# A change to a kernel

A Trainium2 kernel in raw Bass. Each change is traced through the code before it is run; then its result is given, and at the end why.

## The inputs

From the reference program:

~~~python
D_MODEL = 1024
BATCH = 1
SEQ = 512
DEPTH = 2
GRID_W = 64
CTX_LEN = 256
HEAD_DIM = 64
ROPE_THETA = 10000.0
EPS = 1e-6
Q_BLOCK = 128
A_Q_HEADS = 8
A_KV_HEADS = 2
A_WIDTH = A_Q_HEADS * HEAD_DIM
A_KV_WIDTH = A_KV_HEADS * HEAD_DIM
B_WIDTH = D_MODEL // 2
B_WINDOWS = (2, 4, 8, 16)
B_GROUPS = len(B_WINDOWS)
B_GROUP_W = B_WIDTH // B_GROUPS
EVEN_IN = A_WIDTH + 2 * A_KV_WIDTH + B_WIDTH
EVEN_MIX = A_WIDTH + B_WIDTH
C_Q_HEADS = 16
C_KV_HEADS = 4
C_WIDTH = C_Q_HEADS * HEAD_DIM
C_KV_WIDTH = C_KV_HEADS * HEAD_DIM
ODD_IN = C_WIDTH + 2 * C_KV_WIDTH
WINDOW = 128
N_SIDE = WINDOW // Q_BLOCK
BAND_BLOCKS = 2 * N_SIDE + 1
BAND_LEN = BAND_BLOCKS * Q_BLOCK
FFN_HIDDEN = int(math.ceil(8 * D_MODEL / 3 / 256)) * 256
N_EVEN = (DEPTH + 1) // 2
N_ODD = DEPTH // 2
NORM_EPS = 1e-6
A_HEADS = 8
A_NOPE = 64
A_ROPE = 32
A_KV_RANK = 128
A_V_DIM = 64
A_SCALE = (A_NOPE + A_ROPE) ** -0.5
IDX_HEADS = 8
IDX_DIM = 64
TOPK_MAX = 256
B_HEADS = 4
B_QK_DIM = 64
C_HEADS = 16
def setup_inputs(seed=0):
    out = dict(first_inputs(seed))
    for name, value in second_inputs(seed + 1).items():
        if name != "x":
            out[name + "_2"] = value
    return out
def setup_inputs(seed=0):
    import zlib
    import numpy as np
    out = dict(_drawn_inputs(seed))
    spreads = {}
    factors = {'g_pre_mix': 2.685,
     'we_q_gain': 8.0,
     'we_k_gain': 8.0,
     'wo_sink': 64.0,
     'norm_mix_2': 6.447,
     'norm_ffn_2': 6.014,
     'norm_final_2': 8.096,
     'ev_kv_gain_2': 8.0,
     'ev_lambda_2': 7.579,
     'ev_subln_2': 8.0,
     'od_cmp_pe_2': 4.639}
    for name, (base, spread) in spreads.items():
        noise = np.random.default_rng([zlib.crc32(name.encode()), seed]).standard_normal(out[name].shape)
        drawn = base * np.exp(spread * noise) if base else spread * noise
        out[name] = __import__('jax').numpy.asarray(drawn.astype(out[name].dtype))
    for name, factor in factors.items():
        out[name] = (out[name] * factor).astype(out[name].dtype)
    return out
~~~

## The kernel

This version passes the check below. Parts that the changes do not touch are left out, as marked.

~~~python
import math
from contextlib import ExitStack, contextmanager
import numpy as np
import concourse.bass as bass
from concourse import mybir
F32 = mybir.dt.float32
F32R = mybir.dt.float32r
BF16 = mybir.dt.bfloat16
ALU = mybir.AluOpType
ACT = mybir.ActivationFunctionType
AX = mybir.AxisListType
P = 128
D = 1024
DC = D // P
SEQ = 512
CTX = 256
TOK = SEQ + CTX
# ... lines 18 to 29 left out
X_ONLY = [(0, SEQ)]
X_CTX = [(0, SEQ), (SEQ, TOK)]
FFN_CHUNKS = [(0, 8), (8, 16), (16, 22)]
# ... lines 33 to 40 left out
    def __init__(self, eng, sem):
        self.eng, self.sem, self.n, self.i, self.per, self.base = eng, sem, 0, None, 0, 0
# ... lines 43 to 48 left out
    def link(self, ins):
        self.eng.wait_ge(self.sem, self.mark(ins))
# ... lines 51 to 65 left out
        self.sems = {}
# ... lines 67 to 90 left out
    def at(self, name, shape, dt, offset):
        return self.nc.alloc_sbuf_tensor_at(name, shape, dt, offset=self.base0 + offset)
# ... lines 93 to 95 left out
    def __init__(self, kit):
        self.kit = kit
        self.prev = self.next = None
        kit.stages.append(self)
    def sync(self, sp):
        pass
    def tensor(self, pe):
        pass
    def vector(self, dve, chain):
        pass
    def scalar(self, act, chain):
        pass
    def gpsimd(self, pool, chain):
        pass
# ... lines 110 to 117 left out
    def gpsimd(self, pool, chain):
        k = self.kit
        ahead = {"w_lo_ready": 2, "slab_mm": 2, "psum_free0": 1, "psum_free1": 1, "o_free": 2}
        for name in k.counted:
            pool.sem_inc(k.sems[name], 1 + ahead.get(name, 0))
class Pre:
    def __init__(self, kit, cols, shift, groups, hi, lo, twice=False):
        self.kit, self.cols, self.shift, self.groups, self.hi, self.lo, self.twice = kit, cols, shift, groups, hi, lo, twice
        self.T = groups[-1][1]
        self.shift_at = (SEQ, TOK + 2) if twice else (self.T,)
        self.b = {n: kit.reserve(n, c) for n, c in (("pre_hi", DC), ("pre_lo", DC), ("mean_ready", 1), ("r_ready", 1))}
# ... lines 129 to 139 left out
            dve.wait_ge(self.kit.sems["pre_hi"], self.b["pre_hi"] + 1)
            for at in self.shift_at:
                dve.tensor_tensor(self.lo[:, :, at:at + 2], src if n == 2 else src.to_broadcast([P, DC, 2]), self.hi[:, :, at:at + 2].bitcast(F32), ALU.subtract)
    def columns(self, t0, t1):
        return slice(t0 + 2, t1 + 2) if self.twice and t0 >= SEQ else slice(t0, t1)
    def act_hi(self, act, c, m=None):
        k = self.kit
        at = slice(c, c + 1) if isinstance(c, int) else bass.ds(c, 1)
        for j, (t0, t1) in enumerate(self.groups):
            ins = act.activation(self.hi[:, at, self.columns(t0, t1)], k.x[:, at, t0:t1], ACT.Identity, bias=0.0, scale=self.cols[:, j, at])
        ins.then_inc(k.sems["pre_hi"], 1)
    def dve_lo(self, dve, c):
        k = self.kit
        at = slice(c, c + 1) if isinstance(c, int) else bass.ds(c, 1)
        dve.wait_ge(k.sems["pre_hi"], c + (self.b["pre_hi"] + 1))
        for j, (t0, t1) in enumerate(self.groups):
            ins = dve.scalar_tensor_tensor(self.lo[:, at, self.columns(t0, t1)], k.x[:, at, t0:t1], self.cols[:, j, at], self.hi[:, at, self.columns(t0, t1)].bitcast(F32), ALU.mult, ALU.subtract)
        ins.then_inc(k.sems["pre_lo"], 1)
    def act_factor(self, act, chain):
        k, T = self.kit, self.T
        act.wait_ge(k.sems["mean_ready"], self.b["mean_ready"] + 1)
        inverse_root(act, chain, k, k.n_r[:, :T], flat(k.ps[:, 4:6])[:, :T]).then_inc(k.sems["r_ready"], 1)
class Modulation(Stage):
    TILES = 16
# ... lines 164 to 170 left out
        self.pre = Pre(kit, kit.scale_mix[:, 0], kit.shift_mix[:, 0], X_CTX, kit.h_hi, kit.h_lo)
    def sync(self, sp):
        k = self.kit
        def chunk(c):
            sp.dma_start(k.mod_ring[:, c], self.w[c]).then_inc(k.sems[f"mod_in{c}"], 16)
        for dst, src in self.cols_in:
            sp.dma_start(dst, src).then_inc(k.sems["cols_in"], 16)
        chunk(0)
        for dst, src in self.x_in:
# ... lines 180 to 182 left out
        for dst, src in self.consts_in:
# ... lines 184 to 187 left out
        for dst, src in self.rest_in:
# ... lines 189 to 195 left out
    def gpsimd(self, pool, chain):
        k = self.kit
        pool.memset(k.silu_c[:], 0.0).then_inc(k.sems["silu_0"], 1)
        self.next.first_low(pool)
# ... lines 200 to 256 left out
    part = ("shift_mix", "scale_mix", "gate_mix", "shift_ffn", "scale_ffn", "gate_ffn").index(name)
    gain = (None, 0, 1, None, 2, 3)[part]
    dst = (k.shift_mix, k.scale_mix, k.gate_mix, k.shift_ffn, k.scale_ffn, k.gate_ffn)[part]
# ... lines 260 to 269 left out
    def __init__(self, kit, w, first, count, per, groups, parts, gated=False):
        self.kit, self.w, self.first, self.per, self.groups, self.parts = kit, w, first, per, groups, parts
        self.turns, self.ops = count // per, per * len(groups)
        self.double = not gated
        self.b_done = kit.reserve("mrow_done", self.turns)
# ... lines 275 to 283 left out
        act.wait_ge(k.sems["mrow_done"], self.b_done + (m if not self.double else max(m - 1, 0) if isinstance(m, int) else m - 1))
# ... lines 285 to 300 left out
        dve.sem_inc(k.sems["mrow_done"], 1)
    def finish(self, dve, chain):
        k = self.kit
        at = slice(self.first, self.first + self.turns * self.per)
# ... lines 305 to 307 left out
        for l, name, groups in self.parts:
# ... lines 309 to 319 left out
def means(pe, k, bank, squares, T, start=True, stop=True):
    for g, (t0, t1) in enumerate(((0, SEQ), (SEQ, T))[:1 + (T > SEQ)]):
        ins = pe.matmul(k.ps[:, bank + g, 0:t1 - t0], k.ones[:], squares[:, t0:t1], start=start, stop=stop, skip_group_check=True)
    return ins
def inverse_root(act, chain, k, out, mean):
    chain.link(act.activation(out, mean, ACT.Ln, bias=k.eps[:, 0:1]))
    return act.activation(out, out, ACT.Exp, scale=-0.5)
class Gate(Stage):
    def __init__(self, kit, groups, cols, norm_cols, shift, hi, lo, twice=False):
        super().__init__(kit)
        self.groups, self.cols, self.T = groups, cols, groups[-1][1]
        kit.stages[-2].feed(self)
        self.b = {n: kit.reserve(n, c) for n, c in (("y_mean", 1), ("y_rstd", 1), ("gate_t", DC), ("gate_x", DC), ("sq_ready", DC), ("sq_used", DC - 1))}
        self.pre = Pre(kit, norm_cols, shift, groups, hi, lo, twice)
    def pe_squares(self, pe, c):
        k = self.kit
        pe.wait_ge(k.sems["sq_ready"], self.b["sq_ready"] + c + 1)
        means(pe, k, 4, k.n_sq[:, c % 2], self.T, c == 0, c == DC - 1).then_inc(k.sems["sq_used"] if c < DC - 1 else k.sems["mean_ready"], 1)
    def scalar(self, act, chain):
        k, T, b = self.kit, self.T, self.b
        act.wait_ge(k.sems["y_mean"], b["y_mean"] + 1)
        r = flat(k.ps[:, 6:8])[:, :T]
        inverse_root(act, chain, k, r, r).then_inc(k.sems["y_rstd"], 1)
        self.pre.act_shift(act, chain)
        for c in range(DC):
            act.wait_ge(k.sems["gate_x"], b["gate_x"] + c + 1)
# ... lines 346 to 348 left out
                act.wait_ge(k.sems["sq_used"], b["sq_used"] + c - 1)
            act.activation(k.n_sq[:, c % 2, :T], k.x[:, c, :T], ACT.Square, scale=D ** -0.5).then_inc(k.sems["sq_ready"], 1)
# ... lines 351 to 354 left out
        k, T, b = self.kit, self.T, self.b
        r = flat(k.ps[:, 6:8])
        dve.wait_ge(k.sems["y_rstd"], b["y_rstd"] + 1)
# ... lines 358 to 360 left out
            ins.then_inc(k.sems["gate_t"], 1)
# ... lines 362 to 365 left out
            dve.wait_ge(k.sems["gate_t"], b["gate_t"] + c + 1)
            dve.tensor_tensor(k.x[:, c, :T], k.x[:, c, :T], k.n_t[:, c % 2, :T], ALU.add).then_inc(k.sems["gate_x"], 1)
        self.pre.dve_lo(dve, DC - 1)
class Norm(Stage):
    def __init__(self, kit, src, cols, dst):
        super().__init__(kit)
        self.src, self.cols, self.dst, self.T = src, cols, dst, SEQ
        kit.stages[-2].feed(self)
        self.b = {n: kit.reserve(n, 1) for n in ("y_mean", "y_rstd")}
    def scalar(self, act, chain):
        k, r = self.kit, flat(self.kit.ps[:, 6:8])[:, :self.T]
        act.wait_ge(k.sems["y_mean"], self.b["y_mean"] + 1)
        inverse_root(act, chain, k, r, r).then_inc(k.sems["y_rstd"], 1)
    def vector(self, dve, chain):
        k, b, T = self.kit, self.b, self.T
        r = flat(k.ps[:, 6:8])
        dve.wait_ge(k.sems["y_rstd"], b["y_rstd"] + 1)
        for c in range(DC):
            dve.scalar_tensor_tensor(self.dst[:, c], self.src[:, c, 0:T], self.cols[:, 0, c:c + 1], r[:, 0:T], ALU.mult, ALU.mult)
class Linear(Stage):
    def __init__(self, kit, w, hi, lo, groups, mode, dst=None, segs=None, rows=None, norm=None, post=None, tiles=None, close=False, latent=()):
        super().__init__(kit)
        self.rows, self.norm, self.post = rows, norm, post
        self.step = 1 if close else 2
        self.few_rows = rows is not None and mode != "gated" and rows.turns < w.shape[0]
        self.order, self.beside, self.latent, self.to = tiles, None, latent, None
        self.feeds = False
        self.w, self.hi, self.lo, self.mode, self.dst = w, hi, lo, mode, dst
        self.tokens = groups
        self.M, self.KT, self.T = w.shape[0], w.shape[2] // P, groups[-1][1]
        self.shifted = norm is not None and norm.shift is not None
        self.halves = self.shifted and self.T == SEQ
        self.groups = [(0, SEQ // 2), (SEQ // 2, SEQ + 2)] if self.halves else ([(0, SEQ), (SEQ + 2, TOK + 4)] if norm.twice else [(0, SEQ), (SEQ, TOK + 2)]) if self.shifted else groups
        self.segs = segs or [(0, self.M, 1.0)]
        M = self.M
# ... lines 401 to 404 left out
        self.b_mm = kit.reserve("slab_mm", M)
# ... lines 406 to 416 left out
        self.beside = beside
        self.b_out = self.kit.reserve("tile_out", self.M)
    def main(self, s):
        k = self.kit
        return k.ps[:, 2 * s:2 * s + 2, 0:SEQ // 2] if self.halves else flat(k.ps[:, self.step * s:self.step * s + self.step])[:, :self.T]
    def like(self, ap):
        return ap[:, :self.T].rearrange("p (a b) -> p a b", a=2) if self.halves else ap[:, :self.T]
    def columns(self, m):
        return [(0, SEQ // 2), (SEQ // 2, SEQ + 2)] if m in self.latent else self.groups
    def shift_sums(self, s):
        return self.kit.ps[:, 2 * s + 1, SEQ // 2:SEQ // 2 + 2]
    def feed(self, to=None):
        self.feeds, self.to = True, to
        self.b_out, self.b_sq, self.b_sum = (self.kit.reserve(n, self.M - int(n == "sq_used" and to is not None)) for n in ("tile_out", "sq_ready", "sq_used"))
    def square(self, act, m, e):
        k, T = self.kit, self.T
        act.activation(k.f_sq[:, e % 2, :T].unsqueeze(1), self.tile(m), ACT.Square, scale=D ** -0.5).then_inc(k.sems["sq_ready"], 1)
    def tile(self, m):
        m = self.order[m] if self.order else m
        return self.dst[:, bass.ds(m, 1) if not isinstance(m, int) else slice(m, m + 1), :self.T]
    def slot(self, e):
        return (self.n0 + e) % 2
    def slabs(self, eng, body, m0=0, m1=None):
# ... lines 440 to 465 left out
    def high(self, act, m, i, e):
        k, s = self.kit, self.slot(e)
        act.wait_ge(k.sems[f"raw_in{s}"], self.turn(i, e) * 16 + 16)
        act.wait_ge(k.sems["slab_mm"], m + (self.b_mm - 1))
        act.activation(k.w_hi[:, s, 0:self.KT * P], k.w_raw[:, s, 0:self.KT * P], ACT.Copy).then_inc(k.sems["w_hi_ready"], 1)
# ... lines 471 to 473 left out
    def empty(self, eng, scale, m, e, last=False):
# ... lines 475 to 478 left out
        if self.norm:
            r = k.n_r[:, :T].unsqueeze(1)
            if self.latent and m in self.latent:
                tokens, two = X_ONLY, lambda ap: ap.rearrange("p (a b) -> p a b", a=2)
# ... lines 483 to 486 left out
            if self.shifted:
# ... lines 488 to 492 left out
                if self.beside:
                    ins.then_inc(k.sems["tile_out"], 1)
            elif self.beside:
                ins.then_inc(k.sems["tile_out"], 1)
                eng.wait_ge(k.sems["tile_out"], m + (self.b_out + 1))
                eng.sem_inc(k.sems[f"psum_free{s}"], 1)
            else:
                ins.then_inc(k.sems[f"psum_free{s}"], 1)
# ... lines 501 to 507 left out
        if not self.feeds:
            ins.then_inc(k.sems[f"psum_free{s}"], 1)
            return
        ins.then_inc(k.sems["tile_out"], 1)
        eng.wait_ge(k.sems["tile_out"], m + (self.b_out + 1))
        eng.sem_inc(k.sems[f"psum_free{s}"], 1)
# ... lines 514 to 517 left out
        eng.wait_ge(k.sems["sq_ready"], m + (self.b_sq + 1))
        eng.tensor_tensor(k.n_acc[:, :T], k.n_acc[:, :T], k.f_sq[:, e % 2, :T], ALU.add).then_inc(k.sems["sq_used"], 1)
        eng.wait_ge(k.sems["sq_used"], m + (self.b_sum + 1))
    def scalar(self, act, chain):
# ... lines 522 to 529 left out
        elif self.feeds:
            def split(m, e):
                act.wait_ge(k.sems["tile_out"], m + (self.b_out + 1))
# ... lines 533 to 543 left out
            for e in range(2):
# ... lines 545 to 547 left out
                if self.next:
                    self.next.high(act, e, 0, e)
                if isinstance(self.to, Gate) and e == 0:
                    self.to.next.high(act, 0, 0, 0)
            if self.post:
                self.post.act_factor(act, chain)
# ... lines 554 to 560 stand in the diff
                if self.beside:
                    self.beside.scalar(act, chain, m)
            self.slabs(act, body, 2)
            if self.beside:
                for m in range(self.M, self.M + 4):
                    self.beside.scalar(act, chain, m)
        if self.next:
            self.next.first_high(act)
    def gate(self, act, chain):
        k = self.kit
        pairs, T = self.M // 2, self.T
        act.preload_act_table_set("silu_and_others")
        def silu(p, i):
            act.wait_ge(k.sems["gate_in"], p + (self.b_gate + 1))
            for j, (t0, t1) in enumerate(self.tokens if self.shifted else [(0, T)]):
# ... lines 576 to 582 stand in the diff
                self.rows.load(act, i, i, 0)
            silu(i, i)
            self.high(act, i * 2 + 3, i, 3)
            self.high(act, i * 2 + 4, i, 4)
# ... lines 587 to 593 left out
    def low(self, pool, m, i, e):
        k, s = self.kit, self.slot(e)
        pool.wait_ge(k.sems["w_hi_ready"], m + (self.b_hi + 1))
        ins = pool.tensor_tensor(k.w_lo[:, s, 0:self.KT * P], k.w_raw[:, s, 0:self.KT * P], k.w_hi[:, s, 0:self.KT * P].bitcast(F32), ALU.subtract)
        ins.then_inc(k.sems["w_lo_ready"], 1)
    def first_low(self, pool):
        self.low(pool, 0, 0, 0)
        self.low(pool, 1, 0, 1)
    def gpsimd(self, pool, chain):
        if not self.prev:
            self.first_low(pool)
        def body(m, i, e):
            self.low(pool, m, i, e)
            if self.beside:
                self.beside.gpsimd(pool, m)
        self.slabs(pool, body, 2)
        if self.beside:
            for m in range(self.M, self.M + 2):
                self.beside.gpsimd(pool, m)
        if self.next:
# ... lines 614 to 644 stand in the diff
            means(pe, k, 6, k.n_acc, self.T, stop=False)
            pe.wait_ge(k.sems["sq_ready"], self.b_sq + self.M)
            means(pe, k, 6, k.f_sq[:, (self.M - 1) % 2], self.T, start=False).then_inc(k.sems["y_mean"], 1)
    def products(self, pe):
        k = self.kit
        def tile(m, i, e, parts=None, wait=lambda part, c: None):
            s = self.slot(e)
            pe.wait_ge(k.sems["w_hi_ready"], m + (self.b_hi + 1))
            pe.wait_ge(k.sems[f"psum_free{s}"], self.turn(i, e) + 2)
            parts = parts or [(part, c) for part in range(3) for c in range(self.KT)]
            for g, (t0, t1) in enumerate(self.columns(m) if self.latent else self.groups):
                low = g > 0
                for n, (part, c) in enumerate(parts):
                    w, h = ((k.w_hi, self.hi), (k.w_hi, self.lo), (k.w_lo, self.hi))[part]
                    if part == 2 and not low:
                        pe.wait_ge(k.sems["w_lo_ready"], m + (self.b_lo + 1))
                        low = True
# ... lines 662 to 665 left out
            ins.then_inc(k.sems["slab_mm"], 1)
# ... lines 667 to 671 left out
        a, K = self.prev, self.KT
        if isinstance(a, Split):
# ... lines 674 to 678 left out
            order = [c for c in range(K) if c not in a.chunks] + a.chunks
            tile(0, 0, 0, [(part, c) for part in (0, 2, 1) for c in order], wait)
            self.slabs(pe, tile, 1)
# ... lines 682 to 687 stand in the diff
                order += [hi_in(c), (0, 0, c), (0, 2, c), (1, 0, c), (1, 2, c)]
                if isinstance(a, Gate):
                    order.append(lambda c=c: a.pe_squares(pe, c))
                order += [lo_in(c), (0, 1, c), (1, 1, c)]
            self.two(pe, order)
            self.slabs(pe, tile, 2)
            return
        if a and a.post:
            def sums():
                pe.wait_ge(k.sems["sq_used"], a.b_sum + a.M)
                means(pe, k, 4, k.n_acc, self.T).then_inc(k.sems["mean_ready"], 1)
            first, last = range(K // 2), range(K // 2, K)
            order = [x for c in first for x in (hi_in(c), (0, 0, c), (0, 2, c), lo_in(c), (0, 1, c))]
# ... lines 701 to 706 left out
        if a and a.mode == "gated":
            made = lambda n: (lambda: pe.wait_ge(k.sems["act_ready"], a.b_act + n))
            order = [made(K - 1)] + [(0, part, c) for part in range(3) for c in range(K - 1)]
# ... lines 710 to 715 left out
    def vector(self, dve, chain):
        k, T = self.kit, self.T
        if self.norm:
            dve.wait_ge(k.sems["r_ready"], self.norm.b["r_ready"] + 1)
        if self.mode == "gated":
            r = self.like(k.n_r)
            gate, up = self.slot(0), self.slot(1)
            tokens = self.tokens if self.shifted else [(0, T)]
            with chain.loop(self.M // 2, 4 + (2 if self.shifted else 0)) as p:
                dve.wait_ge(k.sems["slab_mm"], p * 2 + (self.b_mm + 1))
# ... lines 726 to 728 left out
                dve.sem_inc(k.sems[f"psum_free{gate}"], 1)
                dve.sem_inc(k.sems["gate_in"], 1)
                dve.wait_ge(k.sems["slab_mm"], p * 2 + (self.b_mm + 2))
                if self.shifted:
                    chain.mark(dve.tensor_copy(k.b_col[:, 1, :], self.shift_sums(up)))
                    chain.link(dve.tensor_tensor(self.like(k.f_t), self.main(up), r, ALU.mult))
                    dve.sem_inc(k.sems[f"psum_free{up}"], 1)
# ... lines 736 to 739 left out
                else:
                    chain.link(dve.tensor_tensor(self.like(k.f_t), self.main(up), r, ALU.mult))
                    dve.sem_inc(k.sems[f"psum_free{up}"], 1)
# ... lines 743 to 747 left out
                dve.tensor_tensor(k.act_lo[:, at, :T], k.f_t[:, :T].unsqueeze(1), k.act_hi[:, at, :T].bitcast(F32), ALU.subtract).then_inc(k.sems["act_ready"], 1)
# ... lines 749 to 755 left out
        for m0, m1, scale in self.segs:
# ... lines 757 to 764 left out
            if self.to:
# ... lines 766 to 768 left out
                if self.rows and not self.few_rows:
                    self.rows.sums(dve, self.M - 1, self.M // 2 - 1, 1)
                continue
            self.slabs(dve, body, m0, m1)
        if self.beside:
            for m in range(self.M, self.M + 2):
# ... lines 775 to 780 stand in the diff
        self.t, self.m0, self.n, self.rot, self.table = t, m0, m1 - m0, rot, table
        self.hi, self.lo, self.lo0, self.T = hi, lo, lo0, T
        self.b_mm = kit.reserve("rot_mm", self.n)
# ... lines 784 to 787 left out
    def turns(self, eng, body, chain=None, per=0):
# ... lines 789 to 795 left out
    def at(self, m, first=None):
        first = self.m0 if first is None else first
        return bass.ds(m + first, 1) if not isinstance(m, int) else slice(first + m, first + m + 1)
# ... lines 799 to 801 left out
    def tensor(self, pe):
        k = self.kit
        def body(m, e):
            self.before(pe, "rot_sum", self.b_a, m, 2)
            pe.matmul(k.ps[:, e % 2, :], self.rot, self.t[:, self.at(m), 0:SEQ], start=True, stop=True).then_inc(k.sems["rot_mm"], 1)
        self.turns(pe, body)
    def gpsimd(self, pool, chain):
        k = self.kit
        def body(m, e):
            self.before(pool, "rot_sum", self.b_a, m, 2)
            pool.tensor_tensor(k.rot_c[:, e % 2, :].unsqueeze(1), self.t[:, self.at(m), 0:SEQ], self.table[:, 0, :].unsqueeze(1), ALU.mult).then_inc(k.sems["rot_cos"], 1)
        self.turns(pool, body)
    def scalar(self, act, chain):
# ... lines 815 to 817 left out
        def body(m, e):
# ... lines 819 to 822 left out
            act.activation(self.hi[:, self.at(m), 0:T], k.rot_q[:, e % 2, 0:T].unsqueeze(1), ACT.Copy).then_inc(k.sems["rot_hi"], 1)
        self.turns(act, body, chain if T > SEQ else None, 1)
    def vector(self, dve, chain):
        k, T = self.kit, self.T
        def low(m, e):
            dve.wait_ge(k.sems["rot_hi"], m + (self.b_h + 1))
            dve.tensor_tensor(self.lo[:, self.at(m, self.lo0), 0:T], k.rot_q[:, e % 2, 0:T].unsqueeze(1), self.hi[:, self.at(m), 0:T].bitcast(F32),
                              ALU.subtract).then_inc(k.sems["rot_done"], 1)
        def body(m, e):
            dve.wait_ge(k.sems["rot_mm"], m + (self.b_mm + 1))
# ... lines 833 to 835 left out
            if self.lo is None:
                dve.tensor_tensor(self.t[:, self.at(m), 0:SEQ], k.rot_s[:].unsqueeze(1), k.rot_c[:, e % 2, :].unsqueeze(1), ALU.add).then_inc(k.sems["rot_sum"], 1)
            else:
                self.before(dve, "rot_done", self.b_d, m, 2)
                dve.tensor_tensor(k.rot_q[:, e % 2, 0:SEQ], k.rot_s[:], k.rot_c[:, e % 2, :], ALU.add).then_inc(k.sems["rot_sum"], 1)
# ... lines 841 to 865 left out
    def at(self, s):
        for n, tile in enumerate(self.tiles):
            if tile["slab"] == s:
                return n
        return None
    def count(self, name, n):
        return self.kit.sems[name], self.b[name] + n
# ... lines 873 to 929 left out
    def __init__(self, kit, linear, rot, table, rot_c, tiles, first_v, v_tok):
        super().__init__(kit, linear, rot, table, rot_c, tiles)
        self.first_v, self.v_tok = first_v, v_tok
        self.b_turned, self.b_tok = kit.reserve("v_turned", 4), kit.reserve("v_tok_in", 4)
# ... lines 934 to 1177 left out
    def gpsimd(self, pool, m):
        pass
    def vector(self, dve, chain, m):
        pass
# ... lines 1182 to 1200 left out
    def count(self, name, n):
        return self.kit.sems[name], self.b[name] + n
    def rest(self):
        return self.kit.sems["rest_in"], 16 * len(self.first.rest_in)
    def tile(self, n):
        return self.linear.tile(n)[:, 0, :]
    def at(self, n):
        return self.linear.order[n]
# ... lines 1209 to 1342 left out
    def tile(self, m):
        return self.linear.tile(m)[:, 0, :]
# ... lines 1345 to 1424 left out
    def gpsimd(self, pool, m):
        if m == 2:
            pool.wait_ge(self.kit.sems["side_in"], self.loaded)
        super().gpsimd(pool, m)
# ... lines 1429 to 1742 left out
    def count(self, name, n):
        return self.kit.sems[name], self.b[name] + n
    def slot(self, p):
        return self.kit.ps[:, 2 * (p % 2):2 * (p % 2) + 2, 0:(p % QT + 1) * P]
# ... lines 1747 to 1848 left out
    def gpsimd(self, pool, chain):
        if not self.adds:
            return
        for b in range(self.B):
            pool.wait_ge(*self.count("part_ready", b + 1))
            self.adds(pool, b).then_inc(self.kit.sems["part_used"], 1)
class PadKeys(Stage):
    def __init__(self, kit, jobs):
        super().__init__(kit)
        self.jobs = jobs
    def scalar(self, act, chain):
        for dst, hi, lo in self.jobs:
            for a, b in ((0, 0), (1, 1), (0, 1)):
                act.activation(dst[64 * b:64 * b + 64, a, 0, :], hi[64 * a:64 * a + 64], ACT.Copy)
    def vector(self, dve, chain):
        for dst, hi, lo in self.jobs:
            for a, b in ((0, 0), (1, 1), (0, 1)):
                dve.tensor_copy(dst[64 * b:64 * b + 64, a, 1, :], lo[64 * a:64 * a + 64])
    def gpsimd(self, pool, chain):
        for dst, hi, lo in self.jobs:
            for part, src in enumerate((hi, lo)):
                pool.tensor_copy(dst[0:64, 1, part, :], src[64:128])
# ... lines 1871 to 1878 left out
    def scalar(self, act, chain):
        for dst, src in self.loads:
            act.dma_start(dst, src).then_inc(self.kit.sems["side_in"], 16)
        if self.wait:
            act.wait_ge(self.kit.sems["side_in"], self.b + 16 * len(self.loads))
class Scale(Stage):
    def __init__(self, kit, steps):
        super().__init__(kit)
        self.steps = steps
    def vector(self, dve, chain):
        self.steps(dve, chain)
# ... lines 1890 to 1959 left out
def window_means(k, u, loads):
    def part(pool, chain, g, n):
# ... lines 1962 to 1970 left out
        src, step, at = 0, 1, 0
        while step < w:
# ... lines 1973 to 1975 left out
            src, step, at = dst, step * 2, at + 1
# ... lines 1977 to 1980 left out
class Split(Stage):
# ... lines 1982 to 1998 left out
    def gpsimd(self, pool, chain):
        if self.next:
            self.next.first_low(pool)
    def vector(self, dve, chain):
        k, S = self.kit, self.kit.sems
        for n, (src, hi, lo) in enumerate(self.tiles):
            dve.wait_ge(S["split_hi"], self.b + n + 1)
            dve.tensor_tensor(lo, k.split_t[:, n % 2, :] if self.in_place else src, hi.bitcast(F32), ALU.subtract).then_inc(S["split_lo"], 1)
class Store(Stage):
    def __init__(self, kit, out, src):
        super().__init__(kit)
        self.out, self.src = out, src
        kit.sem("stored")
    def scalar(self, act, chain):
        act.dma_start(self.out, self.src).then_inc(self.kit.sems["stored"], 16)
        act.wait_ge(self.kit.sems["stored"], 16)
class Step(Stage):
    def __init__(self, kit, act_part):
        super().__init__(kit)
        self.act_part = act_part
    def scalar(self, act, chain):
        self.act_part(act, chain)
def memory(kit):
    H, A, Y, TMP, W, C = 24576, 73984, 123136, 147712, 160000, 184576
# ... lines 2023 to 2035 left out
    k.f_sq = at("f_sq", [P, 2, TOK], F32, TMP)
    k.n_acc = at("n_acc", [P, TOK], F32, TMP + 6144)
    k.w_raw = at("w_raw", [P, 2, KMAX * P], F32, W)
    k.w_hi = at("w_hi", [P, 2, KMAX * P], F32R, W + 8192)
    k.w_lo = at("w_lo", [P, 2, KMAX * P], F32R, W + 16384)
# ... lines 2041 to 2048 stand in the diff
    k.pt6 = at("pt6", [P, 2, 2, 6, 256], F32, H + 6144)
    k.pt4 = at("pt4", [P, 2, 2, 4, 256], F32, H + 6144)
# ... lines 2051 to 2148 left out
def split_out(k, h, chunk, cols, scale=None):
    T, (h_hi, h_lo) = cols, h
    s = scale if scale is not None else 1.0
    def high(act, psum):
        return act.activation(h_hi[:, chunk, T[0]:T[1]], psum, ACT.Copy, scale=s)
    def low(dve, psum):
        hi = h_hi[:, chunk, T[0]:T[1]].bitcast(F32)
        if scale is None:
            return dve.tensor_tensor(h_lo[:, chunk, T[0]:T[1]], psum, hi, ALU.subtract)
        return dve.scalar_tensor_tensor(h_lo[:, chunk, T[0]:T[1]], psum, scale, hi, ALU.mult, ALU.subtract)
    return high, low
def plan(k, d):
# ... lines 2161 to 2165 left out
    rest = [
        (k.c_x[:], d["c_x"]), (k.c_c[:], d["c_c"]), (k.masks_f[:], d["masks"]),
        (k.gains2[:], d["gains2"]), (k.table[:, 0], d["table_axial"]), (k.rot_a[:], d["rot_a"]), (k.rot_b[:], d["rot_b"]),
        (k.block2[:], d["block2"]), (k.cmp_valid[:], d["cmp_valid"]),
        (k.qk_gain[:, 0:2], d["qk_gain"]), (k.pool_scale[:], d["pool_scale"]), (k.sink[:], d["sink"]),
        (k.kv_gain[:], d["kv_gain"]), (k.subln[:, 0:1], d["subln"]), (k.lam[:], d["lam"]), (k.pe[:], d["pe"]), (k.w2[:], d["w2"])]
# ... lines 2172 to 2183 stand in the diff
        return [(a, 2 * n + i, i, True) for i in range(2) for a in range(2)]
    def queries(hi, lo, tile, lo_tile, col0=0, width=256):
        def of(j, n):
            c = slice(col0 + width * n, col0 + width * n + width)
            return hi[:, ds(j, tile), c], lo[:, ds(j, lo_tile), c]
# ... lines 2189 to 2196 left out
    def pair_pv(v, terms, pt, units):
        def pv(pe, o, j, n):
            made = [lambda i=i, a=a: pe.matmul(o[64 * a:64 * a + 64, 256 + i * P:256 + (i + 1) * P],
# ... lines 2200 to 2216 left out
    def v_batches(src, dst, tiles, col):
        made = []
# ... lines 2219 to 2240 left out
    def pool_job(g):
# ... lines 2242 to 2244 left out
        high, low = split_out(k, (k.h_hi, k.h_lo), 4 + g, (0, TOK), k.pool_scale[:, g:g + 1])
# ... lines 2246 to 2285 left out
               None, no_marks, times_spread(lambda j, n, grp=grp: k.o_t1[:, ds(j, 4 * grp), 256 * n:256 * n + 256]), k.pt6, spread=True, sink=sinks,
               queries=queries(k.qkv_hi, k.lo_1, 4 * grp, 4 * grp), meanwhile=second_keys if grp == 0 else None)
# ... lines 2288 to 2297 stand in the diff
    LatentBeside(k, ev_in, k.rot_b[:], k.table[:, 0], k.rot_c2,
                 [{"slab": s} for s in (0, 2, 3, 4, 5)] + [{"slab": s, **small_rope} for s in (7, 12, 13)]
# ... lines 2300 to 2320 left out
    def latent_out(dve, o, b):
        first = 4 + 4 * turns2[b // 2][0] + 2 * turns2[b // 2][1]
# ... lines 2323 to 2351 left out
    pre = Pre(k, k.gains2[:, 2], None, X_ONLY, *k.hb)
# ... lines 2353 to 2367 left out
    def gated(dve, chain, rinv, probs, turn, qi):
        kind, grp, j = turns3[turn]
        first = (8 * grp + j) * 3 + kind + 1
# ... lines 2371 to 2390 left out
    pre = Pre(k, k.gains2[:, 3], None, X_ONLY, *k.hb)
# ... lines 2392 to 2395 left out
def uv_job(k, c, w_in):
# ... lines 2397 to 2401 left out
    high, low = split_out(k, k.ha, c, (0, SEQ))
    return mms, lambda dve, chain, ps: low(dve, ps[:, 0, :]), lambda act, ps: high(act, ps[:, 0, :])
def build(nc, d):
    with ExitStack() as ctx:
# ... lines 2406 to 2422 left out
        def _(sp):
# ... lines 2424 to 2426 left out
        def _(pe):
# ... lines 2428 to 2431 left out
        def _(act):
# ... lines 2433 to 2437 left out
        def _(dve):
# ... lines 2439 to 2443 left out
        def _(pool):
# ... lines 2445 to 2448 left out
def slabs(w, cols=None, rows=None):
# ... lines 2450 to 2455 left out
def columns(v):
    v = v.reshape(v.shape[:-1] + (v.shape[-1] // P, P))
    return np.ascontiguousarray(np.moveaxis(v, -1, 0))
# ... lines 2459 to 2569 left out
~~~

## The check

Each version is built for the chip and then run in the instruction-level simulator with its race detector on. The run must end, and the outputs must be finite and agree with the reference within bounds. A version can fail by a data race, a semaphore race, a deadlock, NaN or inf, wrong values, a read of memory that it has not written, or a refusal by the build. The simulator fills memory that was never written with NaN and refuses most reads of bytes that still belong to an earlier tile.

## Change 1, to the kernel above

~~~diff
--- before.py
+++ after.py
@@ -554,7 +554,7 @@
             return
         else:
             def body(m, i, e):
-                if not (isinstance(self.prev, Gate) and isinstance(m, int) and m == 2):
+                if not (isinstance(self.prev, (Gate, SecondPart)) and isinstance(m, int) and m == 2):
                     self.high(act, m, i, e)
                 if rows:
                     rows.load(act, m, i + 1, e)
@@ -576,7 +576,7 @@
                 ins = act.activation(k.f_s[:, t0:t1], k.f_s[:, t0:t1], ACT.Silu, bias=k.b_col[:, 0, j:j + 1] if self.shifted else 0.0)
             chain.link(ins)
             act.sem_inc(k.sems["silu_ready"], 1)
-        if not isinstance(self.prev, Gate):
+        if not isinstance(self.prev, (Gate, SecondPart)):
             self.high(act, 2, 0, 2)
         with chain.loop(pairs - 2, 1) as i:
             if self.rows:
@@ -614,31 +614,42 @@
             self.next.first_low(pool)
         if isinstance(self.to, Gate):
             self.to.next.first_low(pool)
-    def two(self, pe, order):
-        k, left, begun, low = self.kit, [sum(1 for x in order if isinstance(x, tuple) and x[0] == e) for e in range(2)], set(), set()
-        for step in order:
+    def two(self, pe, order, groups=None):
+        k, begun, low = self.kit, set(), set()
+        one_bank = groups is not None and len(self.groups) == 1
+        groups = groups or self.groups
+        steps = [x if not isinstance(x, tuple) or len(x) == 4 else [x + (g,) for g in range(len(groups))] for x in order]
+        steps = [y for x in steps for y in (x if isinstance(x, list) else [x])]
+        left = {}
+        for x in steps:
+            if isinstance(x, tuple):
+                for key in (x[0], (x[0], x[3])):
+                    left[key] = left.get(key, 0) + 1
+        for step in steps:
             if not isinstance(step, tuple):
                 step()
                 continue
-            e, part, c = step
-            s = self.slot(e)
+            e, part, c, g = step
+            s, (t0, t1) = self.slot(e), groups[g]
             if e not in begun:
                 pe.wait_ge(k.sems["w_hi_ready"], e + (self.b_hi + 1))
                 pe.wait_ge(k.sems[f"psum_free{s}"], self.turn(0, e) + 2)
+                begun.add(e)
             if part == 2 and e not in low:
                 pe.wait_ge(k.sems["w_lo_ready"], e + (self.b_lo + 1))
                 low.add(e)
-            left[e] -= 1
+            for key in (e, (e, g)):
+                left[key] -= 1
             w, h = ((k.w_hi, self.hi), (k.w_hi, self.lo), (k.w_lo, self.hi))[part]
-            for g, (t0, t1) in enumerate(self.groups):
-                ins = pe.matmul(k.ps[:, self.step * s + g, 0:t1 - t0], w[:, s, c * P:(c + 1) * P], h[:, c, t0:t1], start=(e not in begun), stop=(left[e] == 0))
-            begun.add(e)
+            out = k.ps[:, self.step * s, t0:t1] if one_bank else k.ps[:, self.step * s + g, 0:t1 - t0]
+            ins = pe.matmul(out, w[:, s, c * P:(c + 1) * P], h[:, c, t0:t1], start=((e, g) not in begun), stop=(left[e, g] == 0))
+            begun.add((e, g))
             if left[e] == 0:
                 ins.then_inc(k.sems["slab_mm"], 1)
     def tensor(self, pe):
         k = self.kit
         self.products(pe)
-        if self.to:
+        if self.to and not isinstance(self.to, SecondPart):
             pe.wait_ge(k.sems["sq_used"], self.b_sum + self.M - 1)
             if self.rows:
                 pe.wait_ge(k.sems["mrow_done"], self.rows.b_done + self.rows.turns)
@@ -682,6 +693,22 @@
             return
         hi_in = lambda c: (lambda: pe.wait_ge(k.sems["pre_hi"], self.norm.b["pre_hi"] + c + 1))
         lo_in = lambda c: (lambda: pe.wait_ge(k.sems["pre_lo"], self.norm.b["pre_lo"] + c + 1))
+        if isinstance(a, SecondPart):
+            order = []
+            for p in range(2):
+                for c in range(K):
+                    at = p * DC + c
+                    order += [hi_in(at), (0, 0, c, p), (0, 2, c, p), (1, 0, c, p), (1, 2, c, p)]
+                    if p == 1:
+                        order.append(lambda c=c: a.pe_squares(pe, 1, c))
+                    order += [lo_in(at), (0, 1, c, p), (1, 1, c, p)]
+                    if p == 0 and c == 1:
+                        order.append(lambda: a.pe_sums(pe, 1))
+                    if p == 0 and c >= DC - a.LAG - 1:
+                        order.append(lambda c=c: a.pe_squares(pe, 0, c))
+            self.two(pe, order, self.groups if len(self.groups) == 2 else [(0, SEQ // 2), (SEQ // 2, SEQ)])
+            self.slabs(pe, tile, 2)
+            return
         if isinstance(a, (Modulation, Gate)):
             order = []
             for c in range(K):
@@ -775,6 +802,153 @@
                 self.beside.vector(dve, chain, m)
         if self.rows and not self.few_rows:
             self.rows.finish(dve, chain)
+class HalfPre(Pre):
+    def __init__(self, kit, cols, shift, groups, hi, lo, parts, twice=False):
+        super().__init__(kit, cols, shift, groups, hi, lo, twice)
+        self.parts = parts
+        for n in ("pre_hi", "pre_lo"):
+            kit.reserve(n, DC)
+    def of(self, p):
+        return (p if len(self.groups) == 2 else 0), self.parts[p]
+    def part_hi(self, act, p, c):
+        k, (j, (t0, t1)) = self.kit, self.of(p)
+        act.activation(self.hi[:, c:c + 1, self.columns(t0, t1)], k.x[:, c:c + 1, t0:t1], ACT.Identity, bias=0.0, scale=self.cols[:, j, c:c + 1]).then_inc(k.sems["pre_hi"], 1)
+    def part_lo(self, dve, p, c):
+        k, (j, (t0, t1)) = self.kit, self.of(p)
+        dve.wait_ge(k.sems["pre_hi"], self.b["pre_hi"] + p * DC + c + 1)
+        cols = self.columns(t0, t1)
+        dve.scalar_tensor_tensor(self.lo[:, c:c + 1, cols], k.x[:, c:c + 1, t0:t1], self.cols[:, j, c:c + 1], self.hi[:, c:c + 1, cols].bitcast(F32),
+                                 ALU.mult, ALU.subtract).then_inc(k.sems["pre_lo"], 1)
+    def dve_shift(self, dve):
+        if self.shift is not None:
+            dve.wait_ge(self.kit.sems["pre_hi"], self.b["pre_hi"] + DC + 1)
+        super().dve_shift(dve)
+class SecondPart(Linear):
+    LAG = 3
+    def __init__(self, kit, w, hi, lo, first, end, mode, dst, groups, cols, norm_cols, shift, next_hi, next_lo, twice=False):
+        n = first.T
+        super().__init__(kit, w, hi, lo, [(n, end)], mode, dst)
+        self.first, self.parts, self.gate_cols, self.T = first, ((0, n), (n, end)), cols, end - n
+        first.feed(self)
+        self.b_out, self.b_sq, self.b_sum = (kit.reserve(name, self.M - int(name == "sq_used")) for name in ("tile_out", "sq_ready", "sq_used"))
+        self.b = {name: kit.reserve(name, c) for name, c in (("y_mean", 2), ("y_rstd", 2), ("gate_t", 2 * DC), ("gate_x", 2 * DC), ("gate_sq", 2 * DC), ("gate_sum", 2 * DC))}
+        self.pre = HalfPre(kit, norm_cols, shift, groups, next_hi, next_lo, self.parts, twice)
+        self.beside = self.Steps(self)
+    class Steps:
+        def __init__(self, stage):
+            self.stage, self.made = stage, set()
+        def tensor(self, pe, m):
+            if m not in self.made:
+                self.made.add(m)
+                self.stage.side(pe, m)
+    def count(self, name, n):
+        return self.kit.sems[name], self.b[name] + n
+    def tile(self, m):
+        return self.dst[:, m:m + 1, self.parts[1][0]:self.parts[1][1]]
+    def factor(self, p):
+        return self.kit.ps[:, 6 + p, 0:self.parts[p][1] - self.parts[p][0]]
+    def pe_sums(self, pe, p):
+        k, of, t = self.kit, (self.first, self)[p], slice(*self.parts[p])
+        pe.wait_ge(k.sems["sq_used"], of.b_sum + of.M - 1)
+        if of.rows:
+            pe.wait_ge(k.sems["mrow_done"], of.rows.b_done + of.rows.turns)
+        pe.matmul(self.factor(p), k.ones[:], k.n_acc[:, t], start=True, stop=False, skip_group_check=True)
+        pe.wait_ge(k.sems["sq_ready"], of.b_sq + of.M)
+        pe.matmul(self.factor(p), k.ones[:], k.f_sq[:, (of.M - 1) % 2, t], start=False, stop=True, skip_group_check=True).then_inc(k.sems["y_mean"], 1)
+    def pe_squares(self, pe, p, c):
+        k, (t0, t1) = self.kit, self.parts[p]
+        pe.wait_ge(*self.count("gate_sq", p * DC + c + 1))
+        pe.matmul(k.ps[:, 4 + p, 0:t1 - t0], k.ones[:], k.n_sq[:, c % 2, t0:t1], start=(c == 0), stop=(c == DC - 1), skip_group_check=True).then_inc(k.sems["gate_sum"], 1)
+    def side(self, pe, m):
+        if m == 1:
+            self.pe_sums(pe, 0)
+        if self.LAG + 1 <= m < self.M:
+            self.pe_squares(pe, 0, m - self.LAG - 1)
+    def tensor(self, pe):
+        self.products(pe)
+    def gpsimd(self, pool, chain):
+        for m in range(2, self.M):
+            self.low(pool, m, 0, m)
+        self.next.first_low(pool)
+    def scalar(self, act, chain):
+        k, S = self.kit, self.kit.sems
+        def root(p):
+            act.wait_ge(*self.count("y_mean", p + 1))
+            inverse_root(act, chain, k, self.factor(p), self.factor(p)).then_inc(S["y_rstd"], 1)
+        def square(p, c):
+            t0, t1 = self.parts[p]
+            if p * DC + c >= 2:
+                act.wait_ge(*self.count("gate_sum", p * DC + c - 1))
+            act.activation(k.n_sq[:, c % 2, t0:t1], k.x[:, c, t0:t1], ACT.Square, scale=D ** -0.5).then_inc(S["gate_sq"], 1)
+        def chunk(p, c):
+            act.wait_ge(*self.count("gate_x", p * DC + c + 1))
+            self.pre.part_hi(act, p, c)
+            square(p, c)
+        def norm(p):
+            t0, t1 = self.parts[p]
+            act.wait_ge(*self.count("gate_sum", (p + 1) * DC))
+            return inverse_root(act, chain, k, k.n_r[:, t0:t1], k.ps[:, 4 + p, 0:t1 - t0])
+        for m in range(self.M):
+            t0, t1 = self.parts[1]
+            act.wait_ge(S["tile_out"], self.b_out + m + 1)
+            act.activation(k.f_sq[:, m % 2, t0:t1].unsqueeze(1), self.tile(m), ACT.Square, scale=D ** -0.5).then_inc(S["sq_ready"], 1)
+            if m + 2 < self.M:
+                self.high(act, m + 2, (m + 2) // 2, m % 2)
+            else:
+                e = m + 2 - self.M
+                self.next.high(act, e, 0, e)
+            if m == self.LAG - 1:
+                root(0)
+            if m >= self.LAG:
+                chunk(0, m - self.LAG)
+        chunk(0, DC - self.LAG)
+        root(1)
+        for c in range(DC - self.LAG + 1, DC):
+            chunk(0, c)
+        self.pre.act_shift(act, chain)
+        for c in range(DC - 1):
+            chunk(1, c)
+        norm(0)
+        act.wait_ge(*self.count("gate_x", 2 * DC))
+        square(1, DC - 1)
+        self.pre.part_hi(act, 1, DC - 1)
+        norm(1).then_inc(S["r_ready"], 1)
+        self.next.high(act, 2, 0, 2)
+    def vector(self, dve, chain):
+        k, S = self.kit, self.kit.sems
+        t0, t1 = self.parts[1]
+        chain.link(dve.memset(k.n_acc[:, t0:t1], 0.0))
+        def chunk(p, c):
+            (j, (a, b)), at = self.pre.of(p), p * DC + c
+            if c == 0:
+                dve.wait_ge(*self.count("y_rstd", p + 1))
+            dve.scalar_tensor_tensor(k.n_t[:, c % 2, a:b], k.y[:, c, a:b], self.gate_cols[:, j, c:c + 1], self.factor(p), ALU.mult, ALU.mult).then_inc(S["gate_t"], 1)
+            if p == 1 and c == 1:
+                self.pre.dve_shift(dve)
+            if at >= 1:
+                self.pre.part_lo(dve, (at - 1) // DC, (at - 1) % DC)
+            dve.wait_ge(*self.count("gate_t", at + 1))
+            dve.tensor_tensor(k.x[:, c, a:b], k.x[:, c, a:b], k.n_t[:, c % 2, a:b], ALU.add).then_inc(S["gate_x"], 1)
+        for m in range(self.M):
+            s = self.slot(m % 2)
+            dve.wait_ge(S["slab_mm"], self.b_mm + m + 1)
+            dst, src = self.tile(m), self.main(s).unsqueeze(1)
+            ins = dve.tensor_tensor(dst, src, dst, ALU.add) if self.mode == "add" else dve.tensor_copy(dst, src)
+            ins.then_inc(S["tile_out"], 1)
+            dve.wait_ge(S["tile_out"], self.b_out + m + 1)
+            dve.sem_inc(S[f"psum_free{s}"], 1)
+            if m >= self.LAG:
+                chunk(0, m - self.LAG)
+            if m < self.M - 1:
+                if m >= 1:
+                    dve.wait_ge(S["sq_used"], self.b_sum + m)
+                dve.wait_ge(S["sq_ready"], self.b_sq + m + 1)
+                dve.tensor_tensor(k.n_acc[:, t0:t1], k.n_acc[:, t0:t1], k.f_sq[:, m % 2, t0:t1], ALU.add).then_inc(S["sq_used"], 1)
+        for c in range(DC - self.LAG, DC):
+            chunk(0, c)
+        for c in range(DC):
+            chunk(1, c)
+        self.pre.part_lo(dve, 1, DC - 1)
 class Rope(Stage):
     def __init__(self, kit, t, m0, m1, rot, table, hi=None, lo=None, lo0=0, T=SEQ):
         super().__init__(kit)
@@ -2041,8 +2215,8 @@
     k.final = at("final", [P, DC, SEQ], F32, Y)
     k.mod_ring = at("mod_ring", [P, DC, Modulation.TILES * P], F32, H)
     k.x_sq = at("x_sq", [P, 2, TOK], F32, Y)
-    k.n_sq = at("n_sq", [P, 2, TOK], F32, A)
-    k.n_t = at("n_t", [P, 2, TOK], F32, A + 6144)
+    k.n_sq = at("n_sq", [P, 2, TOK], F32, A + 18432)
+    k.n_t = at("n_t", [P, 2, TOK], F32, A + 43008)
     k.qkv, k.qkv_hi = at("qkv", [P, 12, TOK], F32, A), at("qkv_hi", [P, 12, TOK], F32R, A)
     k.qkv2, k.qkv2_hi = at("qkv2", [P, 26, SEQ], F32, A), at("qkv2_hi", [P, 26, SEQ], F32R, A)
     k.probs = at("probs", [P, 2, TOK], F32, H)
@@ -2172,12 +2346,17 @@
     first = Modulation(k, d["w_mod"], [(k.c_cols[:], d["c_cols"])], [(k.x[:, :, 0:SEQ], d["x"]), (k.x[:, :, SEQ:TOK], d["ctx"])], consts, rest, (k.masks[:], k.masks_f[:]))
     def rows(first, count, per, groups, parts, gated=False):
         return ModRows(k, d["w_mod_rows"], first, count, per, groups, parts, gated)
-    def ffn(l, groups, h, norm, beside={}, post=None):
+    def halved(w, hi, lo, n, end, mode, groups, *gate, rows=None, twice=False):
+        first = Linear(k, w, hi, lo, [(0, n)], mode, k.y, rows=rows)
+        return SecondPart(k, w, hi, lo, first, end, mode, k.y, groups, *gate, twice=twice)
+    def ffn(l, groups, h, norm, beside={}, post=None, halves=None):
         for c, (c0, c1) in enumerate(FFN_CHUNKS):
             Linear(k, d[f"ffn_in{l}_{c}"], *h, groups, "gated", norm=norm, rows=rows(*beside["in", c], gated=True) if ("in", c) in beside else None)
             out_rows = rows(*beside["out", c]) if ("out", c) in beside else None
             if l >= 2:
                 Linear(k, d[f"ffn_out{l}_{c}"], k.act_hi, k.act_lo, groups, "add", k.x, post=post if c == len(FFN_CHUNKS) - 1 else None)
+            elif halves and c == len(FFN_CHUNKS) - 1:
+                return halves(d[f"ffn_out{l}_{c}"])
             else:
                 Linear(k, d[f"ffn_out{l}_{c}"], k.act_hi, k.act_lo, groups, "copy" if c == 0 else "add", k.y, rows=out_rows)
     def four(n):
@@ -2288,10 +2467,9 @@
     Load(k, [(k.table[:, 0], d["table64"]), (k.table[:, 1], d["table32"])], wait=False)
     latent_in = k.side_in
     Split(k, [(k.o_t1[:, m, :], *in_h(m, SEQ)) for m in range(8)], chunks=range(8))
-    Linear(k, d["wo_out"], k.h_hi, k.h_lo, X_ONLY, "copy", k.y)
-    g = Gate(k, X_ONLY, k.gate_mix[:, 1], k.scale_ffn[:, 1], k.shift_ffn[:, 1, 0:1], k.h_hi, k.h_lo)
-    ffn(1, X_ONLY, (k.h_hi, k.h_lo), g.pre)
-    g = Gate(k, X_ONLY, k.gate_ffn[:, 1], k.gains2[:, 0], None, *k.ha)
+    g = halved(d["wo_out"], k.h_hi, k.h_lo, SEQ // 2, SEQ, "copy", X_ONLY, k.gate_mix[:, 1], k.scale_ffn[:, 1], k.shift_ffn[:, 1, 0:1], k.h_hi, k.h_lo)
+    g = ffn(1, X_ONLY, (k.h_hi, k.h_lo), g.pre,
+            halves=lambda w: halved(w, k.act_hi, k.act_lo, SEQ // 2, SEQ, "add", X_ONLY, k.gate_ffn[:, 1], k.gains2[:, 0], None, *k.ha))
     ev_in = Linear(k, d["ev_in"], *k.ha, X_ONLY, "copy", k.qkv2,
                    [(0, 1, HD ** -0.5), (1, 2, 8 ** -0.5), (2, 7, 1.0), (7, 8, A_SCALE), (8, 18, 1.0), (18, 22, HD ** -0.5), (22, 26, 1.0)], norm=g.pre, tiles=EV_TILES, close=True)
     small_rope = {"rot": k.rot_a[:], "table": k.table[:, 1]}
~~~

### Trace

1. The diff, in order.
- `Linear.scalar` and `gate`: `high` of slab 2 is also skipped when the previous stage is a `SecondPart`.
- `two`: steps may carry a group index; start and stop are kept per (slab, group); a one-bank form is added.
- `tensor`: the closing means are skipped when `to` is a `SecondPart`.
- `products`: a new order for a `SecondPart` predecessor.
- `HalfPre` and `SecondPart`: new, with the gate and norm work on banks 4 to 7, and semaphores that include `y_mean`, `y_rstd`, `gate_t`, `gate_x`, `gate_sq`, `gate_sum`, `pre_hi`, `pre_lo`, `r_ready`.
- `memory`: `n_sq` and `n_t` move inside A.
- `plan`: the two layer-1 `Gate`s become halved linears.

2. Does the one-bank form lose sums? `ev_in` has `close=True`, so step is 1, and its groups are 0:256 and 256:512 of one bank. The second `start=True` clears the written-bits of the whole bank. All p=0 products precede p=1 in `order`, and `left[e, g]` reaches 0 for group 0 first, so group 0 receives no later accumulation. The Trainium skill's PSUM page says that the start flag clears bits and not data. Group 0's values survive. For the gated successor the groups are (0,256) and (256,514), on banks 2s and 2s+1, apart from each other.

3. Memory moves. `n_sq` covers 2*768*4 = 6144 bytes, A+18432 to A+24576. `n_t` covers A+43008 to A+49152 = 123136 = Y, so it stops where `y` begins. The last FFN chunk has 22-16 = 6 slices. If act_hi and act_lo start at A and A+24576, those slices end at A+18432 and A+43008, and both scratch buffers are clear. The lines placing act_hi, act_lo and ha are left out.

4. Does writing the next operand in place race with the second half? For `wo_out`, `part_hi(0, c)` writes h_hi columns 0:256 while the second part reads columns 256:512. The first half's reads are over: `y_mean` for part 0 follows all of the first linear's tiles. `part_hi(1, 0)` needs `gate_x` 9, hence `y_rstd` 2, hence `sq_ready` for all M tiles of the second part; every one of its products has then finished. This closes by that chain.

5. Can the interleaving inside `SecondPart` block itself? DC = 8, LAG = 3.
- First trips: ACT at m=2 does root(0), fed by `pe_sums(0)` in the side work at m=1. At m=3 DVE makes chunk(0,0) and `gate_x` 1; ACT follows.
- Middle: side work at m=4 to 7 makes `gate_sum` 1 to 4. ACT chunk(0,5) squares at index 5 and needs `gate_sum` 4, which is present.
- Root(1) needs `pe_sums(1)`, placed after c=1 in the successor's order. That needs `pre_lo` 2, made in DVE chunks (0,1) and (0,2), already past. No cycle there.
- Chunk(0,6) needs `gate_sum` 5, issued at c=4; chunk(0,7) needs 6, issued at c=5 after `pre_lo` of 5, made in DVE chunk(0,6).
- `pre_lo` of (0,7) is made in DVE chunk(1,0), after `y_rstd` 2, which root(1) supplies.
- Last: norm(0) waits for `gate_sum` 8; `square(1, 7)` needs 14, from `pe_squares(1, 5)`; norm(1) waits for 16. Each is produced without needing its waiter.

6. Do the reservations match the increments? The passing code counts `sq_used` exactly in `Gate`, which reserves DC-1 = 7, and `pe_squares` increments it for c < 7 only.
- `y_mean` 2 and 2. `y_rstd` 2 and 2. `gate_t`, `gate_x`, `gate_sq` and `gate_sum` 16 and 16. `pre_hi` and `pre_lo`: 8 from `Pre`, 8 more from `HalfPre`, 16 increments. `r_ready` 1 and 1.
- `mean_ready`: `HalfPre.__init__` calls `super().__init__`, whose line reserves `("mean_ready", 1)`. Which line increments it?

7. In `Gate` the last `pe_squares` increments `mean_ready`. `SecondPart.pe_squares` always ends in `.then_inc(k.sems["gate_sum"], 1)`, and `norm` waits on `gate_sum`. `pe_sums` increments `y_mean`. No new line increments `mean_ready`. Two `Gate`s that did so were removed, so two reserved counts are never delivered.

8. Does anything later wait on it? `plan` next makes `pre = Pre(k, k.gains2[:, 2], None, X_ONLY, *k.hb)`, and later one for gains2[:, 3]. The `ffn` with l >= 2 passes `post` to its last linear. `Linear.scalar` then calls `self.post.act_factor`, which runs `act.wait_ge(self.kit.sems["mean_ready"]...)` in the form `act.wait_ge(k.sems["mean_ready"], self.b["mean_ready"] + 1)`. Let N be the count really delivered before that stage. The base is N+2, so the wait asks for N+3 (the common initial offset moves both sides). PE delivers one more in `sums()`, giving N+1.

9. Could a later increment fill the gap? The remaining printed source is the second post's `sums()`, one count, giving N+2 at most. It also lies behind products needing `r_ready`, which ACT would set only after the blocked wait. ACT stays blocked, then DVE at `r_ready`, then PE.

10. The body of `reserve` is left out. Its use as a running base is shown by `HalfPre` reserving twice to extend one range, and by the M-1 counts in `feed`.

11. Forecast. Layer 1 itself traces clean in order, banks and columns. The certain fault is `mean_ready`: two counts reserved and never incremented, so the first `act_factor` afterwards waits two counts too high on every schedule. The kernel is expected to hang there, with no earlier fault found.

Verdict before the run: it deadlocks (chance of passing: 8 in 100).

### Result

The version deadlocked.

~~~text
DeadlockException: Deadlock detected!
simulate(): machine quiescent with 8 timeline(s) still parked — deadlock:
  Core 0: ACT waits for PE, PE waits for ACT.
  The program has branches, so an instruction said to be still to come may never run.
  Core 0: ACT is stuck at I-14950 (Activation, kernel.py:325): mean_ready (Sem127) is 5 and must be >= 7. PE I-9292 (Matmult, kernel.py:322) would add 1, but comes 503 instructions after I-8676, where PE is stuck; 1 more instruction would add to it.
  Core 0: PE is stuck at I-8676 (RegisterAlu, just before kernel.py:675): w_hi_ready (Sem129) is 227 and must be >= 228. ACT I-14960 (Activation, kernel.py:470) would add 1, but comes 7 instructions after I-14950, where ACT is stuck; 82 more instructions would add to it.
  Core 0: DVE is stuck at I-19952 (EventSemaphore): met_act (Sem233) is 40 and must be >= 41. ACT I-14953 (Drain, just before kernel.py:572) would add 1, but comes 3 instructions after I-14950, where ACT is stuck; 18 more instructions would add to it.
  Core 0: PL is stuck at I-22829 (EventSemaphore, just after kernel.py:597): met_act (Sem233) is 40 and must be >= 41. ACT I-14953 (Drain, just before kernel.py:572) would add 1, but comes 3 instructions after I-14950, where ACT is stuck; 18 more instructions would add to it.
  Core 0: SP is stuck at I-23379 (FusedRegOps, just before kernel.py:462): w_lo_ready (Sem100) is 229 and must be >= 230. PL I-22840 (TensorTensor, kernel.py:597) would add 1,
~~~

## Trying a fix

Steps 6 to 8 found this fault. ACT I-14950 needs mean_ready at 7 and finds 5: the gap of two is one uncollected `HalfPre` reservation per `SecondPart`. PE's w_hi_ready at 227 against 228 only follows ACT. Each closing `pe_squares` has to deliver that count.

~~~diff
--- before.py
+++ after.py
@@ -832,5 +832,5 @@
         first.feed(self)
         self.b_out, self.b_sq, self.b_sum = (kit.reserve(name, self.M - int(name == "sq_used")) for name in ("tile_out", "sq_ready", "sq_used"))
-        self.b = {name: kit.reserve(name, c) for name, c in (("y_mean", 2), ("y_rstd", 2), ("gate_t", 2 * DC), ("gate_x", 2 * DC), ("gate_sq", 2 * DC), ("gate_sum", 2 * DC))}
+        self.b = {name: kit.reserve(name, c) for name, c in (("y_mean", 2), ("y_rstd", 2), ("gate_t", 2 * DC), ("gate_x", 2 * DC), ("gate_sq", 2 * DC), ("gate_sum", 2 * DC - 1))}
         self.pre = HalfPre(kit, norm_cols, shift, groups, next_hi, next_lo, self.parts, twice)
         self.beside = self.Steps(self)
@@ -859,5 +859,6 @@
         k, (t0, t1) = self.kit, self.parts[p]
         pe.wait_ge(*self.count("gate_sq", p * DC + c + 1))
-        pe.matmul(k.ps[:, 4 + p, 0:t1 - t0], k.ones[:], k.n_sq[:, c % 2, t0:t1], start=(c == 0), stop=(c == DC - 1), skip_group_check=True).then_inc(k.sems["gate_sum"], 1)
+        done = "mean_ready" if p == 1 and c == DC - 1 else "gate_sum"
+        pe.matmul(k.ps[:, 4 + p, 0:t1 - t0], k.ones[:], k.n_sq[:, c % 2, t0:t1], start=(c == 0), stop=(c == DC - 1), skip_group_check=True).then_inc(k.sems[done], 1)
     def side(self, pe, m):
         if m == 1:
@@ -887,5 +888,8 @@
         def norm(p):
             t0, t1 = self.parts[p]
-            act.wait_ge(*self.count("gate_sum", (p + 1) * DC))
+            if p == 0:
+                act.wait_ge(*self.count("gate_sum", DC))
+            else:
+                act.wait_ge(S["mean_ready"], self.pre.b["mean_ready"] + 1)
             return inverse_root(act, chain, k, k.n_r[:, t0:t1], k.ps[:, 4 + p, 0:t1 - t0])
         for m in range(self.M):
~~~

The sixteenth square sum now raises `mean_ready`, and `norm(1)` waits for exactly that count, so both reservations are delivered. `gate_sum` gets 15 counts for 15 reserved; its highest other wait is 14, in `square(1, 7)`. The reservation and the two uses must agree, and they do. The remaining risk is a second fault hidden by the hang, such as wrong values or an overlap between `k.ha` and the activations, whose placement is left out. Chance of passing: 80 in 100.

The patched version passed the check.

The run confirms that delivering the two reserved counts ends the hang, and that nothing behind it failed; the patched version was not run on a chip. The patch cures the fault: it adds no wait and gives up no part of the change. "Each closing `pe_squares` has to deliver that count" is too strong, since leaving `mean_ready` out of what `HalfPre` reserves would also balance the books. No further place to mend shows in the printed code.

## Why change 1 failed

The deciding rule comes from the code: every count reserved on a semaphore that a later stage waits on must be delivered, by whichever stage, because the next user's base is built on the reservation. Before the change each layer-1 `Gate` paid its `Pre` in its own last `pe_squares`.

A chip would hang too, since the increments still to come stand behind the blocked wait; the Trainium skill's debugging page names unsatisfiable semaphore waits as a usual cause of hangs.

The trace in hindsight. Steps 6 to 8 decided the case and hold; the patched version's pass bears them out.

Step 9 is false in "then DVE at `r_ready`, then PE": DVE is parked on `met_act`, 40 of 41, and PE on `w_hi_ready`, 227 of 228, both supplied by ACT instructions behind I-14950. Its ceiling "giving N+2 at most" is false too: the message counts two additions still to come, which would make N+3, or 7. The wait hangs because PE cannot get to them while ACT is blocked.

Step 3 rested on an unseen placement of act_hi, act_lo and ha; the pass found no fault there. Step 10 inferred `reserve` from its uses; 5 against 7 supports its running base. The failing run had already got past both `SecondPart`s, which bears out step 5's finding that they do not block themselves.

To carry over. When a new stage subclasses a helper that reserves semaphore counts in its constructor, list every reserved name and find the increment that pays it, especially where a replaced stage used to make that increment; a shortfall in a count that the new stage does not itself wait for can show only at a later user's wait.
